# A change to a kernel

A Trainium2 kernel in Tile for eight cores. Each change is traced through the code before it is run; then its result is given, and at the end why.

## The inputs

From the reference program:

~~~python
D_MODEL = 2048
BATCH = 1
SEQ = 256
DEPTH = 1
CHUNK = 64
N_MEM = 256
MIX_WIDTH = D_MODEL
CONV_CH = MIX_WIDTH // 2
CONV_WIDTH = 31
SGU_CH = MIX_WIDTH - CONV_CH
SGU_GROUPS = 8
SGU_GROUP_DIM = SGU_CH // SGU_GROUPS
GMLP_CHUNK = 128
XA_HEADS = 4
XA_HEAD_DIM = D_MODEL // XA_HEADS
D_FF = 5632
MACARON_SCALE = 0.5
RMS_EPS = 1e-6
LN_EPS = 1e-5
kernel_name = "hybrid_conformer_conv_gmlp_macaron"
_drawn_inputs = setup_float32
def setup_float32(seed: int = 0) -> dict:
    key = jax.random.key(0)
    ks = jax.random.split(key, 32)
    L, D, F = DEPTH, D_MODEL, D_FF
    def nrm(k, shape, fan_in):
        return jax.random.normal(k, shape, jnp.float32) * (fan_in ** -0.5)
    def gain(k, shape):
        return 1.0 + 0.05 * jax.random.normal(k, shape, jnp.float32)
    def bias(k, shape, s=0.02):
        return s * jax.random.normal(k, shape, jnp.float32)
    return {
        "x": jax.random.normal(ks[0], (BATCH, SEQ, D), jnp.float32),
        "mem": jax.random.normal(ks[1], (BATCH, N_MEM, D), jnp.float32),
        "ffn1_norm": gain(ks[2], (L, D)),
        "ffn1_w_in": nrm(ks[3], (L, D, 2 * F), D),
        "ffn1_w_out": nrm(ks[4], (L, F, D), F),
        "mix_norm": gain(ks[5], (L, D)),
        "w_mix_in": nrm(ks[6], (L, D, 2 * CONV_CH + 2 * SGU_CH), D),
        "conv_w": nrm(ks[7], (L, CONV_WIDTH, CONV_CH), CONV_WIDTH),
        "conv_b": bias(ks[8], (L, CONV_CH)),
        "conv_ln_g": gain(ks[9], (L, CONV_CH)),
        "conv_ln_b": bias(ks[10], (L, CONV_CH)),
        "sgu_ln_g": gain(ks[11], (L, SGU_CH)),
        "sgu_ln_b": bias(ks[12], (L, SGU_CH)),
        "sgu_w": nrm(ks[13], (L, SGU_GROUPS, GMLP_CHUNK, GMLP_CHUNK), GMLP_CHUNK),
        "sgu_b": 1.0 + 0.1 * jax.random.normal(ks[14], (L, SGU_GROUPS, GMLP_CHUNK), jnp.float32),
        "out_norm_conv": gain(ks[15], (L, CONV_CH)),
        "out_norm_sgu": gain(ks[16], (L, SGU_CH)),
        "w_mix_out": nrm(ks[17], (L, MIX_WIDTH, D), MIX_WIDTH),
        "xattn_norm": gain(ks[18], (L, D)),
        "mem_norm": gain(ks[19], (L, D)),
        "w_q": nrm(ks[20], (L, D, D), D),
        "w_kv": nrm(ks[21], (L, D, 2 * D), D),
        "w_o": nrm(ks[22], (L, D, D), D),
        "ffn2_norm": gain(ks[23], (L, D)),
        "ffn2_w_in": nrm(ks[24], (L, D, 2 * F), D),
        "ffn2_w_out": nrm(ks[25], (L, F, D), F),
        "final_norm": gain(ks[26], (D,)),
    }
def setup_float32(seed=0):
    import zlib
    import numpy as np
    out = dict(_drawn_inputs(seed))
    spreads = {}
    factors = {'conv_b': 2.772,
     'conv_ln_b': 5.714,
     'sgu_ln_g': 3.541,
     'sgu_ln_b': 8.0,
     'xattn_norm': 8.0,
     'mem_norm': 8.0,
     'ffn2_norm': 3.941}
    for name, (base, spread) in spreads.items():
        noise = np.random.default_rng([zlib.crc32(name.encode()), seed]).standard_normal(out[name].shape)
        drawn = base * np.exp(spread * noise) if base else spread * noise
        out[name] = __import__('jax').numpy.asarray(drawn.astype(out[name].dtype))
    for name, factor in factors.items():
        out[name] = (out[name] * factor).astype(out[name].dtype)
    return out
def setup_inputs():
    return {k: jnp.asarray(v).astype(jnp.bfloat16) for k, v in setup_float32(0).items()}
~~~

## The kernel

This version passes the check below.

~~~python
from contextlib import ExitStack, contextmanager
import concourse.bass as bass
import concourse.tile as tile
from concourse import mybir
from concourse.masks import make_identity
BF = mybir.dt.bfloat16
H = mybir.dt.float16
F32 = mybir.dt.float32
I32 = mybir.dt.int32
ALU = mybir.AluOpType
ACTF = mybir.ActivationFunctionType
AX = mybir.AxisListType
GROUPS = [list(range(8))]
ALL8 = ("core_a", "core_b", "hbm")
D = 2048
KT = 16
FPC = 704
RMS_EPS = 1e-6
LN_EPS = 1e-5
def input_shard_spec():
    v = (None, ALL8)
    return {
        "ffn1_w_out": (None, ALL8, None),
        "ffn2_w_out": (None, ALL8, None),
        "mix_norm": v,
        "xattn_norm": v,
        "ffn2_norm": v,
        "final_norm": (ALL8,),
        "conv_w": (None, None, ALL8),
        "conv_b": v,
        "conv_ln_g": v,
        "conv_ln_b": v,
        "sgu_ln_g": v,
        "sgu_ln_b": v,
        "sgu_w": (None, ALL8, None, None),
        "sgu_b": (None, ALL8, None),
        "out_norm_conv": v,
        "out_norm_sgu": v,
        "w_mix_out": (None, None, ALL8),
        "w_q": (None, None, ("core_a", "core_b")),
        "w_o": (None, None, ALL8),
    }
BEHIND = {
    "rs1_0": 5,
    "e2_0": 6,
    "rs1_1": 3,
    "e3_0": 4.5,
    "e2_1": 4.5,
    "e4_0": 4.5,
    "e3_1": 3,
    "ek": 3,
    "e5_0": 3,
    "e4_1": 4.5,
    "ev": 3,
    "e6_0": 4.5,
    "e5_1": 3,
    "e7_0": 9,
    "e6_1": 4.5,
    "e7_1": 40,
}
class Plan:
    def __init__(self, dma):
        self.dma, self.on, self.gate, self.pe_end, self.end = dma, False, 0.0, 0.0, 0.0
        self.free = {"PE": 0.0, "ACT": 0.0, "DVE": 1.0, "Pool": 0.0}
        self.avail, self.arr = {}, {}
    def op(self, eng, name, args, kw):
        if not self.on:
            return
        aps = [a for a in list(args) + list(kw.values()) if hasattr(a, "shape") and hasattr(a, "name")]
        if not aps:
            return
        out = kw.get("out", aps[0])
        ins = [a for a in aps if a is not out]
        outs = [out] + [kw[k] for k in ("accum_out",) if k in kw]
        n = 1
        for d in out.shape[1:]:
            n *= d
        if eng == "PE":
            n = ins[-1].shape[-1] if name == "transpose" else n
            d = n * (0.0021 if ins[-1].dtype == F32 else 0.00052)
        elif eng == "ACT":
            d = 0.1 + n * 0.00083 + (0.09 if len(outs) > 1 else 0.0)
        elif eng == "DVE":
            if name in ("tensor_reduce", "reduce_max"):
                n = 1
                for e in ins[0].shape[1:]:
                    n *= e
            d = 0.07 + n * (0.0006 if out.dtype == H and n > 300 else 0.001)
        else:
            d = 0.55
        t = self.free[eng]
        for a in ins:
            t = max(t, self.avail.get(a.name, 0.0) + 0.13)
        t += d
        self.free[eng] = t
        for o in outs:
            self.avail[o.name] = t if eng != "PE" else t + 0.07
        if eng == "PE":
            self.pe_end = t
        self.end = max(self.end, t)
    def load(self, nm, dur):
        self.dma = max(self.dma, self.gate) + dur
        self.arr[nm] = self.dma + 1.8
    def send(self, nm, dur, src, dst):
        t = max(self.free["Pool"], self.avail.get(src.name, 0.0) + 0.1)
        self.free["Pool"] = t + 0.1
        self.gate = t + 1.0
        self.dma = max(self.dma, t + 0.5) + dur
        self.arr[nm] = self.avail[dst.name] = self.dma + 0.9
    def run(self, threads):
        live = []
        for prio, g in threads:
            wait, pe, tmin = next(g)
            live.append([tmin, prio, pe, g, None])
        now = 0.0
        while live:
            for x in live:
                if x[4] and all(n in self.arr for n in x[4]):
                    x[0], x[4] = max([x[0], now] + [self.arr[n] for n in x[4]]), None
            cand = [
                (max(x[0], self.free["PE"] if x[2] > 0.25 else 0.0), x[1], i) for i, x in enumerate(live) if not x[4]
            ]
            best = None
            for key, prio, i in sorted(cand):
                pe = live[i][2]
                if any(p < prio and live[j][2] > 0 and k < key + pe - 0.5 for k, p, j in cand if j != i):
                    continue
                best = i
                break
            if not cand:
                raise RuntimeError("the plan waits for " + repr([x[4] for x in live]))
            if best is None:
                best = min(cand)[2]
            x = live[best]
            self.end = self.pe_end = max(x[0], 0.0)
            try:
                wait, pe, tmin, *prio = next(x[3])
                now = max(now, x[0]); print("STEP prio %d key %.1f -> end %.1f pe_end %.1f" % (x[1],x[0],self.end,self.pe_end),{k:round(v,1) for k,v in self.free.items()},round(self.dma,1))
                x[0], x[2] = self.end if wait > 0.25 else self.pe_end, pe
                if isinstance(tmin, tuple):
                    x[4] = tmin
                else:
                    x[0] = max(x[0], tmin)
                if prio:
                    x[1] = prio[0]
            except StopIteration:
                live.pop(best)
class Eng:
    def __init__(self, eng, name, plan):
        self.eng, self.name, self.plan = eng, name, plan
    def __getattr__(self, attr):
        f = getattr(self.eng, attr)
        def call(*args, **kw):
            self.plan.op(self.name, attr, args, kw)
            return f(*args, **kw)
        return call
def kernel(tc, ins, outs):
    nc = tc.nc
    V, A, G, T, S = nc.vector, nc.scalar, nc.gpsimd, nc.tensor, nc.sync
    ET = mybir.EngineType
    pid_s = S.partition_id()
    pid_v = V.partition_id()
    M = Plan(14.5)
    V, A, G, T = Eng(V, "DVE", M), Eng(A, "ACT", M), Eng(G, "Pool", M), Eng(T, "PE", M)
    with ExitStack() as es:
        es.enter_context(nc.allow_non_contiguous_dma(reason="small vectors"))
        const = es.enter_context(tc.tile_pool(name="const", bufs=1))
        wpool = es.enter_context(tc.tile_pool(name="wpool", bufs=1))
        act = es.enter_context(tc.tile_pool(name="act", bufs=1))
        work = es.enter_context(tc.tile_pool(name="work", bufs=2))
        psA = es.enter_context(tc.tile_pool(name="psA", bufs=5, space=bass.MemoryType.PSUM))
        psB = es.enter_context(tc.tile_pool(name="psB", bufs=3, space=bass.MemoryType.PSUM))
        loads = []
        depth = [3]
        queue = []
        gate = [None]
        def after(i, on, why):
            tc.add_manual_dep(
                i.ins, on.ins.name, mybir.DependencyInfo(mybir.DependencyClass.Sync, mybir.DependencyReason.DATA), reason=why
            )
        def load(out, in_, nm=None):
            i = S.dma_start(out=out, in_=in_)
            if M.on:
                n = 1
                for d in in_.shape:
                    n *= d
                M.load(nm, n * 2 / 330e3 * (2 if in_.shape[-1] < 256 else 1))
            if gate[0] is not None:
                after(i, gate[0], "behind a send")
            elif len(loads) >= depth[0]:
                after(i, loads[-depth[0]], "pace loads")
            loads.append(i); print("LOAD %s %.1f" % (nm, M.dma))
            return i
        vec1 = const.tile([16, 128], BF, name="vec1")
        S.dma_start(out=vec1[:], in_=ins["ffn1_norm"][0, :].rearrange("(k p) -> k p", p=128))
        xn_t = act.tile([128, 2, D], BF, name="xn", tag="natA")
        xn = [xn_t[:, 0, :], xn_t[:, 1, :]]
        load(xn[0], ins["x"][0, 0:128, :])
        idf = const.tile([128, 128], F32, name="idf")
        make_identity(nc, idf[:])
        idb = const.tile([128, 128], BF, name="idb")
        V.tensor_copy(out=idb[:], in_=idf[:])
        idh = const.tile([128, 128], H, name="idh")
        V.tensor_copy(out=idh[:], in_=idf[:])
        onesf = const.tile([128, 128], F32, name="onesf")
        V.memset(onesf[:], 1.0)
        onesb = const.tile([128, 128], BF, name="onesb")
        V.memset(onesb[:], 1.0)
        mhalf = const.tile([128, 2], F32, name="mhalf")
        V.memset(mhalf[:], -0.5)
        zero = const.tile([128, 1], F32, name="zero")
        V.memset(zero[:], 0.0)
        oD = const.tile([128, 2], BF, name="oD")
        V.memset(oD[:, 0:1], 1.0 / D)
        V.memset(oD[:, 1:2], 1.0 / 1024)
        vecs = const.tile([64, 128], BF, name="vecs")
        V.memset(vecs[:], 0.0)
        apad = const.tile([128, 30 + 256], H, name="apad")
        V.memset(apad[:, 0:30], 0.0)
        sel = const.tile([128, 64], F32, name="sel")
        V.tensor_scalar(sel[:], idf[:, bass.ds((pid_v % 2) * 64, 64)], 512.0, None, ALU.mult)
        dummy = const.tile([128, 1], F32, name="dummy")
        SEG = [(0, 0, 256), (1, 0, 320), (0, 256, 448), (1, 320, 384)]
        OFF = [0, 256, 576, 1024]
        F0 = (0, 128, 320, 448, 576, 256)
        def ffn_loads(pre, w_in, w_out):
            wv = w_in[0].rearrange("(k p) f -> p k f", p=128)
            win, wout, todo = [], [], []
            def one_in(gu, c0, cn, off, kc):
                if len(win) <= kc:
                    win.append(wpool.tile([128, 8, 1408], BF, name=f"{pre}win{kc}", tag=f"win{kc}"))
                load(
                    win[kc][:, :, off : off + cn],
                    wv[:, kc * 8 : kc * 8 + 8, bass.ds(pid_s * FPC + (gu * 5632 + c0), cn)],
                    f"{pre}in{off}",
                )
            def one_out(k):
                kp = 128 if k < 5 else 64
                t = wpool.tile([128, D], BF, name=f"{pre}wout{k}", tag=f"wout{k}")
                if k == 5:
                    G.memset(t[64:128, :], 0.0)
                load(t[:kp, :], w_out[0, F0[k] : F0[k] + kp, :], f"{pre}out{k}")
                wout.append(t)
            for (gu, c0, cn), off in zip(SEG, OFF):
                for kc in range(2):
                    todo.append(lambda gu=gu, c0=c0, cn=cn, off=off, kc=kc: one_in(gu, c0, cn, off, kc))
            for k in range(6):
                todo.append(lambda k=k: one_out(k))
            return win, wout, todo
        win1, wout1, todo = ffn_loads("f1", ins["ffn1_w_in"], ins["ffn1_w_out"])
        todo[0]()
        todo[1]()
        load(xn[1], ins["x"][0, 128:256, :])
        for f in todo[2:]:
            f()
        xs_own = []
        for h in range(2):
            t = const.tile([128, 256], BF, name=f"xso{h}")
            S.dma_start(out=t[:], in_=ins["x"][0, h * 128 : (h + 1) * 128, bass.ds(pid_s * 256, 256)])
            xs_own.append(t)
        wmi = wpool.tile([128, KT, 4, 128], BF, name="wmi")
        wmiv = ins["w_mix_in"][0].rearrange("(k p) f -> p k f", p=128)
        def q_mi(b, c):
            load(wmi[:, c * 8 : c * 8 + 8, b, :], wmiv[:, c * 8 : c * 8 + 8, bass.ds(pid_s * 128 + b * 1024, 128)], f"wmi{b}")
        wkvv = ins["w_kv"][0].rearrange("(k p) f -> p k f", p=128)
        def get(nm, shape, tag, dt=BF):
            if nm not in w:
                w[nm] = wpool.tile(shape, dt, name=nm, tag=tag)
            return w[nm]
        def q_16(nm, tag, v, c):
            load(get(nm, [128, KT, 256], tag)[:, c * 8 : c * 8 + 8, :], v[:, c * 8 : c * 8 + 8, :], nm)
        def q_mo(b):
            v = ins["w_mix_out"][0].rearrange("(k p) f -> p k f", p=128)
            load(get(f"wmo{b}", [128, 8, 256], f"wout{4+b}")[:], v[:, b * 8 : b * 8 + 8, :], "wmo")
        def q_q(c):
            wqv = ins["w_q"][0].rearrange("(k p) f -> p k f", p=128)
            load(get(f"wq{c}", [128, 4, 512], f"wout{c}")[:], wqv[:, c * 4 : c * 4 + 4, :], "wq")
        wov = ins["w_o"][0].rearrange("(k p) f -> p k f", p=128)
        w = {}
        def two(fn, *a, need=None):
            for c in range(2):
                queue.append((need, lambda c=c: fn(*a, c)))
        def q_mem(h):
            load(memn[:, h, :], ins["mem"][0, h * 128 : (h + 1) * 128, :], f"mem{h}")
        memn = act.tile([128, 2, D], BF, name="memn", tag="natA")
        for c in range(2):
            q_mi(1, c)
        q_mem(0)
        depth[0] = 2
        q_mem(1)
        q_mi(0, 0)
        flags = set()
        queue.append((None, lambda: q_mi(0, 1)))
        two(q_mi, 3)
        two(q_16, "wk", "wk0", wkvv[:, :, bass.ds(pid_s * 256, 256)])
        two(q_mi, 2)
        two(q_mo, need="outB")
        for c in range(4):
            queue.append(("outB", lambda c=c: q_q(c)))
        two(q_16, "wv", "wk1", wkvv[:, :, bass.ds(pid_s * 256 + 2048, 256)])
        two(q_16, "wo", "wk0", wov, need="K")
        vT = const.tile([128, 64], F32, name="vT")
        row = {}
        def gcol(nm, i):
            return vT[:, row[nm] + i : row[nm] + i + 1]
        def rpow(out, ms):
            p, n = ms.shape
            G.tensor_tensor(out, ms, mhalf[0:p, 0:n], ALU.pow)
        def transpose_q(src, gT, dst, h, q):
            pt = psB.tile([128, 4, 128], BF, name="npt", tag="s")
            for j in range(4):
                T.transpose(pt[:, j, :], src[:, (q * 4 + j) * 128 : (q * 4 + j + 1) * 128], idb[:])
            if q % 2 == 0:
                gb = gT[:, q * 4 : q * 4 + 4].unsqueeze(2).to_broadcast([128, 4, 128])
                V.tensor_tensor(dst[:, q * 4 : q * 4 + 4, h * 128 : (h + 1) * 128], pt[:], gb, ALU.mult)
            else:
                for j in range(4):
                    k = q * 4 + j
                    A.activation(dst[:, k, h * 128 : (h + 1) * 128], pt[:, j, :], ACTF.Copy, scale=gT[:, k : k + 1])
        def transpose_g(src, gT, dst, h):
            for q in range(4):
                transpose_q(src, gT, dst, h, q)
        def row_ss(src, r):
            jk = work.tile([128, D], BF, name="nxs", tag="big")
            ss = work.tile([128, 1], F32, name="nss")
            A.activation(jk[:], src, ACTF.Square, scale=D**-0.5, accum_out=ss[:])
            V.tensor_scalar(ss[:], ss[:], RMS_EPS, None, ALU.add)
            rpow(r, ss[:])
        ex, sem = {}, {}
        sent = set()
        cur = [None, set(), ""]
        @contextmanager
        def phase(stream, bufs):
            for nm, (shape, tag) in bufs.items():
                ex[nm] = (wpool if tag.startswith("win") else act).tile(shape, H, name=nm, tag=tag)
            with tc.collective(
                replica_groups=GROUPS, shared_outs=[ex[n][:] for n in bufs], sems=len(bufs), stream=stream
            ) as c:
                sem.update(zip(bufs, c.sems))
                cur[:] = c, set(bufs), stream
                yield
        def send(nm, src, last, pattern, delta, n):
            ensure(nm)
            inc = cur[0].remote_dma_broadcast_einops(ex[nm][:].bitcast(I32), src.bitcast(I32), remote_sem=sem[nm], **pattern)
            cur[0].wait_inc(sem[nm], inc, acquire=[ex[nm][:]])
            M.send(nm, n * 0.00284, src, ex[nm]); print("SEND %s start %.1f arr %.1f" % (nm, M.arr[nm]-0.9-n*0.00284, M.arr[nm]))
            cur[1].discard(nm)
            if not cur[1]:
                M.arr["after " + cur[2]] = 0.0
            end = M.dma + BEHIND.get(nm, 0)
            gate[0] = last
            i = 0
            while M.dma < end - 0.8:
                j = [j for j, (need, f) in enumerate(queue) if need is None or need in flags]
                if not j:
                    break
                if i == 4:
                    gate[0] = None
                queue.pop(j[0])[1]()
                i += 1
            gate[0], M.gate = None, 0.0
        def gather(nm, src, last, delta):
            send(nm, src, last, {"repeat": "R p f -> S p R f"}, delta, src.shape[1])
        def a2a(nm, src, last, delta):
            send(nm, src, last, {"rearrange": "R p S f -> S p R f"}, delta, src.shape[2])
        def await_(*nms):
            yield (0, 0, nms)
        def in_mm(win, xk, ps, off):
            for k in range(KT):
                T.matmul(ps, win[k // 8][:, k % 8, off : off + 128], xk(k), start=(k == 0), stop=(k == KT - 1))
        def off_g(f):
            return f * 128 if f < 2 else 640 + (f - 2) * 128
        def off_u(f):
            return 256 + f * 128 if f < 2 else 1024 + (f - 2) * 128
        def new_hid():
            hid = work.tile([128, 6, 128], H, name="hid")
            V.memset(hid[64:128, 5, :], 0.0)
            return hid
        def hid_evac(hid, f, gp, up, Rb):
            n = 128 if f < 5 else 64
            g = work.tile([128, 128], F32, name="ff_g", tag="w512", bufs=8)
            V.tensor_tensor(g[:n, :], gp, Rb[:n, :], ALU.mult)
            u = work.tile([128, 128], F32, name="ff_u", tag="w512", bufs=8)
            V.tensor_tensor(u[:n, :], up, Rb[:n, :], ALU.mult)
            th = work.tile([128, 128], F32, name="ff_th", tag="w512", bufs=8)
            A.activation(th[:n, :], g[:n, :], ACTF.Tanh, scale=0.5)
            V.tensor_tensor(u[:n, :], g[:n, :], u[:n, :], ALU.mult)
            V.scalar_tensor_tensor(hid[:n, f, :], th[:n, :], 1.0, u[:n, :], ALU.add, ALU.mult)
        def ffn_tile(win, xk, Rb, hid, f):
            ps = psA.tile([128, 2, 128], F32, name="ffps", tag="a")
            if f < 5:
                in_mm(win, xk, ps[:, 0, :], off_g(f))
                in_mm(win, xk, ps[:, 1, :], off_u(f))
                hid_evac(hid, f, ps[:, 0, :], ps[:, 1, :], Rb)
            else:
                in_mm(win, xk, ps[:, 0, :], 512)
                hid_evac(hid, f, ps[64:128, 0, :], ps[0:64, 0, :], Rb)
        def out_N(wout, hid, send, q):
            ps = psA.tile([128, 512], F32, name="fops2", tag="a")
            for k in range(6):
                T.matmul(ps[:], hid[:, k, :], wout[k][:, q * 512 : q * 512 + 512], start=(k == 0), stop=(k == 5))
            return A.copy(send[:, q * 512 : q * 512 + 512], ps[:])
        def sum8(nm):
            r = ex[nm]
            t1 = work.tile([128, 4, 256], H, name="s8a", tag="w2k")
            V.tensor_tensor(t1[:], r[:, 0:4, :], r[:, 4:8, :], ALU.add)
            t2 = work.tile([128, 2, 256], H, name="s8b", tag="w1k", bufs=5)
            V.tensor_tensor(t2[:], t1[:, 0:2, :], t1[:, 2:4, :], ALU.add)
            t3 = work.tile([128, 256], F32, name="s8c", tag="w1k", bufs=5)
            V.tensor_tensor(t3[:], t2[:, 0, :], t2[:, 1, :], ALU.add)
            return t3
        def x_pay(x, gname):
            pay = work.tile([128, 258], H, name="xpay", tag="pay", bufs=3)
            sq = work.tile([128, 2, 128], BF, name="xsq", tag="w512", bufs=8)
            A.activation(sq[:], x[:], ACTF.Square)
            for c in range(2):
                V.tensor_scalar(pay[:, c * 128 : c * 128 + 128], x[:, c, :], gcol(gname, c), None, ALU.mult)
            return pay, sq
        def x_send(pay, sq, nm):
            ps = psB.tile([128, 1], F32, name="ssps", tag="s")
            for c in range(2):
                T.matmul(ps[:], sq[:, c, :], oD[:, 0:1], start=(c == 0), stop=(c == 1))
            last = V.tensor_scalar(pay[:, 256:258].bitcast(F32), ps[:], RMS_EPS / 8, None, ALU.add)
            gather(nm, pay[:], last, 0.9)
        def recv_stat(nm, c0, n):
            st = work.tile([128, n], F32, name=f"rst{n}")
            v = ex[nm][:, :, c0 : c0 + 2 * n].bitcast(F32).rearrange("p r s -> p s r")
            V.tensor_reduce(out=st[:], in_=v, axis=AX.X, op=ALU.add)
            return st
        def bcast_rows(cols, n):
            dg = work.tile([128, 2, 128], F32, name="bdg", tag="w1k", bufs=5)
            for i in range(n):
                V.tensor_scalar(dg[:, i, :], idf[:], cols[:, i : i + 1], None, ALU.mult)
            ps = psB.tile([128, 2, 128], F32, name="bps", tag="s")
            T.matmul(ps[:, 0:n, :], onesf[:], dg[:, 0:n, :], start=True, stop=True)
            return ps
        def recv_x(nm):
            st = recv_stat(nm, 256, 1)
            r = work.tile([128, 1], F32, name="rx")
            rpow(r[:], st[:])
            e = ex[nm]
            def xk(k):
                return e[:, k // 2, (k % 2) * 128 : (k % 2) * 128 + 128]
            return xk, r
        def rb_of(r):
            ps = bcast_rows(r, 1)
            Rb = work.tile([128, 128], F32, name="Rb")
            A.copy(Rb[:], ps[:, 0, :])
            return Rb
        x1, x2, x3, x3n, Rx, hid1, xres = {}, {}, {}, {}, {}, {}, {}
        xT = act.tile([128, KT, 256], H, name="xT", tag="xT")
        g1T = const.tile([128, 16], F32, name="g1T")
        gch = const.tile([128, 1], F32, name="gch")
        diag = const.tile([128, 31, 128], BF, name="diag")
        sbias = const.tile([128, 128], F32, name="sbias")
        swT = const.tile([128, 128], BF, name="swT")
        kown = const.tile([128, 4, 256], H, name="kown")
        Bt = const.tile([128, 8, 256], H, name="Bt")
        def xk1(h):
            return lambda k: xT[:, k, h * 128 : (h + 1) * 128]
        def small_loads():
            r0 = 0
            for nm, src, n in [
                ("mem", ins["mem_norm"][0, :], 16),
                ("mix", ins["mix_norm"][0, :], 2),
                ("xattn", ins["xattn_norm"][0, :], 2),
                ("ffn2", ins["ffn2_norm"][0, :], 2),
                ("gconv", ins["out_norm_conv"][0, :], 1),
                ("gsgu", ins["out_norm_sgu"][0, :], 1),
                ("slg", ins["sgu_ln_g"][0, :], 1),
            ]:
                G.dma_start(out=vecs[r0 : r0 + n, :], in_=src.rearrange("(k p) -> k p", p=128))
                row[nm] = r0
                r0 += n
            G.dma_start(out=vecs[r0 : r0 + 31, :], in_=ins["conv_w"][0, :, :])
            row["convw"] = r0
            def bload(nm, src, n):
                t = const.tile([128, n], BF, name=nm)
                G.dma_start(out=t[:], in_=src.partition_broadcast(128))
                w[nm] = t
            w["sw"] = const.tile([128, 128], BF, name="sw")
            G.dma_start(out=w["sw"][:], in_=ins["sgu_w"][0, 0, :, :])
            for nm, src in [("cb", ins["conv_b"][:, :]), ("sb", ins["sgu_b"][0, :, :])]:
                w[nm] = const.tile([128, 128], BF, name=nm)
                G.memset(w[nm][:], 0.0)
                G.dma_start(out=w[nm][0:1, :], in_=src)
            bload("clg", ins["conv_ln_g"][0, :], 128)
            bload("clb", ins["conv_ln_b"][0, :], 128)
            bload("slb", ins["sgu_ln_b"][0, :], 128)
            bload("gfin", ins["final_norm"][:], 256)
        def late_consts():
            pv = psB.tile([128, 64], BF, name="pv", tag="s")
            T.transpose(pv[:], vecs[:], idb[0:64, 0:64])
            V.tensor_copy(out=vT[:], in_=pv[:])
            V.tensor_scalar(gch[:], gcol("gconv", 0), 0.5, None, ALU.mult)
            psw = psB.tile([128, 128], BF, name="psw", tag="s")
            T.transpose(psw[:], w["sw"][:], idb[:])
            V.tensor_copy(out=swT[:], in_=psw[:])
            V.memset(swT[64:128, 0:64], 0.0)
            pb = psB.tile([128, 128], F32, name="psb", tag="s")
            T.matmul(pb[:], onesb[:], w["sb"][:], start=True, stop=False)
            T.matmul(pb[:], w["slb"][:], swT[:], start=False, stop=True)
            V.tensor_copy(out=sbias[:], in_=pb[:])
        def residuals():
            for h in range(2):
                pt = psB.tile([128, 2, 128], BF, name="xrp", tag="s")
                for c in range(2):
                    T.transpose(pt[:, c, :], xs_own[h][:, c * 128 : (c + 1) * 128], idb[:])
                t = const.tile([128, 2, 128], F32, name=f"xres{h}")
                V.tensor_copy(out=t[:], in_=pt[:])
                xres[h] = t
        def diags(a, b):
            for k in range(a, b):
                V.tensor_scalar(diag[:, k, :], idb[:], gcol("convw", k), 0.5, ALU.mult, ALU.mult)
        def ffn1_start():
            pv1 = psB.tile([128, 16], BF, name="pv1", tag="s")
            T.transpose(pv1[:], vec1[:], idb[0:16, 0:16])
            V.tensor_copy(out=g1T[:], in_=pv1[:])
            rr = work.tile([128, 2], F32, name="xrr")
            for h in range(2):
                hid1[h] = new_hid()
            ps = {}
            def gates(h, fs):
                for f in fs:
                    ps[h, f] = psA.tile([128, 2, 128], F32, name="ffps", tag="a")
                    in_mm(win1, xk1(h), ps[h, f][:, 0, :], off_g(f))
            def ups(h, fs):
                for f in fs:
                    in_mm(win1, xk1(h), ps[h, f][:, 1, :], off_u(f))
                    hid_evac(hid1[h], f, ps[h, f][:, 0, :], ps[h, f][:, 1, :], Rx[h])
            transpose_g(xn[0], g1T, xT, 0)
            row_ss(xn[0], rr[:, 0:1])
            gates(0, (0, 1))
            transpose_g(xn[1], g1T, xT, 1)
            row_ss(xn[1], rr[:, 1:2])
            small_loads()
            gates(1, (0, 1))
            for h in range(2):
                Rx[h] = rb_of(rr[:, h : h + 1])
            ups(0, (0, 1))
            ups(1, (0, 1))
            gates(0, (2, 3, 4))
            ffn_tile(win1, xk1(0), Rx[0], hid1[0], 5)
            ups(0, (2, 3, 4))
            late_consts()
        def out_first():
            snd = work.tile([128, 16, 128], H, name="rs_send", tag="big")
            ps = []
            for k in range(6):
                yield (0, 1.0, (2.0, 2.4, 3.2, 4.9, 6.6, 7.4)[k])
                if k == 0:
                    ps = [psA.tile([128, 4, 128], F32, name="fops", tag="a") for q in range(4)]
                for ct in range(16):
                    T.matmul(ps[ct // 4][:, ct % 4, :], wout1[k][:, ct * 128 : ct * 128 + 128], hid1[0][:, k, :], start=(k == 0 and ct % 4 == 0), stop=(k == 5 and ct % 4 == 3))
                diags(k * 5, min(31, k * 6 + 6) if k == 5 else k * 5 + 5)
            last = []
            for q in range(4):
                cp = A.copy if q % 2 == 0 else V.tensor_copy
                last.append(cp(snd[:, q * 4 : q * 4 + 4, :], ps[q][:]))
            a2a("rs1_0", snd[:].rearrange("p (s c) t -> p s (c t)", s=8), last[3], 0)
            yield from chain(0)
        def second():
            for f in (2, 3, 4, 5):
                yield (0, 2.0 if f < 5 else 1.0, 0)
                ffn_tile(win1, xk1(1), Rx[1], hid1[1], f)
                if f == 2:
                    residuals()
                if 2 < f < 5:
                    mem_ss(0, f * 2 - 6, f * 2 - 4)
            A.activation(dummy[:], zero[:], ACTF.Gelu)
            flags.add("inB")
            M.arr["inB"] = 0.0
            snd = work.tile([128, 16, 128], H, name="rs_send", tag="big")
            for q in range(4):
                ps = psA.tile([128, 4, 128], F32, name="fops", tag="a")
                for c in range(4):
                    yield (0, 0.4, 0)
                    for k in range(6):
                        T.matmul(ps[:, c, :], wout1[k][:, (q * 4 + c) * 128 : (q * 4 + c + 1) * 128], hid1[1][:, k, :], start=(k == 0), stop=(k == 5))
                last = A.copy(snd[:, q * 4 : q * 4 + 4, :], ps[:])
                mem_ss(1, q, q + 1)
            flags.add("outB")
            M.arr["outB"] = 0.0
            a2a("rs1_1", snd[:].rearrange("p (s c) t -> p s (c t)", s=8), last, 0)
            yield from chain(1)
        mixst = {}
        def chain(h):
            yield from await_(f"rs1_{h}")
            t3 = sum8(f"rs1_{h}")
            x = act.tile([128, 2, 128], F32, name=f"x1_{h}", tag=f"x{h}", bufs=2)
            V.scalar_tensor_tensor(x[:].rearrange("p c t -> p (c t)"), t3[:], 0.25, xres[h][:].rearrange("p c t -> p (c t)"), ALU.mult, ALU.add)
            x1[h] = x
            pay, sq = x_pay(x, "mix")
            yield (2.6, 0.1, 0)
            x_send(pay, sq, f"e2_{h}")
            yield (0, 0.5, M.arr[f"e2_{h}"])
            xk, r = recv_x(f"e2_{h}")
            pg = psA.tile([128, 2, 128], F32, name="mig", tag="a")
            for b in (1, 0):
                for k in range(KT):
                    if b == 0 and k == 12:
                        Rb = rb_of(r)
                    elif k % 4 == 0 and b + k < 17 and (b, k) != (1, 0):
                        yield (0, 0.3, 0)
                    T.matmul(pg[:, b, :], wmi[:, k, b, :], xk(k), start=(k == 0), stop=(k == KT - 1))
            t = work.tile([128, 2, 128], F32, name="mi_t", tag="w1k", bufs=5)
            for b in (1, 0):
                V.tensor_tensor(t[:, b, :], pg[:, b, :], Rb[:], ALU.mult)
            th = work.tile([128, 128], F32, name="mi_th", tag="w512", bufs=8)
            A.activation(th[:], t[:, 1, :], ACTF.Tanh, scale=0.5)
            V.scalar_tensor_tensor(apad[:, 30 + h * 128 : 30 + h * 128 + 128], th[:], 1.0, t[:, 0, :], ALU.add, ALU.mult)
            st = work.tile([128, 4], F32, name="mi_st")
            yield (1.5, 0.5, 0)
            pc = psB.tile([128, 128], F32, name="cps", tag="s")
            T.matmul(pc[:], onesb[:], w["cb"][:], start=True, stop=False)
            for k in range(31):
                if k % 8 == 7:
                    yield (0, 0.5, 0)
                T.matmul(pc[:], apad[:, h * 128 + k : h * 128 + k + 128], diag[:, k, :], start=False, stop=(k == 30))
            cs = work.tile([128, 128], F32, name="mi_cs")
            A.activation(cs[:], pc[:], ACTF.Identity, accum_out=st[:, 0:1])
            jk2 = work.tile([128, 128], F32, name="mi_jk", tag="w512", bufs=8)
            A.activation(jk2[:], cs[:], ACTF.Square, accum_out=st[:, 1:2])
            yield from await_("wmi3")
            yield (0, 0.5, M.arr["wmi3"])
            pu = psA.tile([128, 2, 128], F32, name="miu", tag="a")
            for k in range(KT):
                if k == 8:
                    yield (0, 0.5, 0)
                T.matmul(pu[:, 0, :], xk(k), wmi[:, k, 3, :], start=(k == 0), stop=(k == KT - 1))
            vs = work.tile([128, 128], F32, name="mi_vs")
            A.activation(vs[:], pu[:, 0, :], ACTF.Gelu, scale=r[:], accum_out=st[:, 2:3])
            jk = work.tile([128, 128], F32, name="mi_jk", tag="w512", bufs=8)
            last = A.activation(jk[:], vs[:], ACTF.Square, accum_out=st[:, 3:4])
            if h == 1:
                yield from await_("after p1")
            gather(f"e3_{h}", st[:].bitcast(H), last, 2.6)
            cg = work.tile([128, 128], F32, name="mi_cg", tag="w512", bufs=8)
            V.tensor_tensor(cg[:], cs[:], w["clg"][:], ALU.mult)
            yield (0, 0, M.arr[f"e3_{h}"])
            s4 = recv_stat(f"e3_{h}", 0, 4)
            mv = work.tile([128, 2, 2], F32, name="mm_mv")
            V.tensor_scalar(mv[:].rearrange("p a b -> p (a b)"), s4[:], 1.0 / 1024, None, ALU.mult)
            mu = mv[:, :, 0]
            var = work.tile([128, 2], F32, name="mm_var")
            V.scalar_tensor_tensor(var[:], mu, -1.0, mu, ALU.mult, ALU.mult)
            V.scalar_tensor_tensor(var[:], mv[:, :, 1], LN_EPS, var[:], ALU.add, ALU.add)
            rs = work.tile([128, 2], F32, name="mm_rs")
            rpow(rs[:], var[:])
            pay = work.tile([128, 260], H, name="ypay", tag="pay", bufs=3)
            vb = work.tile([128, 128], H, name="mm_vb", tag="w512", bufs=8)
            V.tensor_scalar(vb[:], vs[:], mv[:, 1, 0:1], rs[:, 1:2], ALU.subtract, ALU.mult)
            yield from await_("wmi2")
            for k in range(KT):
                if k % 8 == 0:
                    yield (0, 0.5, 0)
                T.matmul(pu[:, 1, :], wmi[:, k, 2, :], xk(k), start=(k == 0), stop=(k == KT - 1))
            us = work.tile([128, 128], F32, name="mi_us")
            V.tensor_tensor(us[:], pu[:, 1, :], Rb[:], ALU.mult)
            A.activation(us[:], us[:], ACTF.Gelu)
            yield (0, 0, 0)
            nm_ = work.tile([128, 1], F32, name="mm_nm")
            V.scalar_tensor_tensor(nm_[:], mv[:, 0, 0:1], -1.0, rs[:, 0:1], ALU.mult, ALU.mult)
            z = work.tile([128, 128], F32, name="mm_z", tag="w512", bufs=8)
            V.scalar_tensor_tensor(z[:], w["clg"][:], nm_[:], w["clb"][:], ALU.mult, ALU.add)
            V.scalar_tensor_tensor(z[:], cg[:], rs[:, 0:1], z[:], ALU.mult, ALU.add)
            th = work.tile([128, 128], F32, name="mm_th", tag="w512", bufs=8)
            A.activation(th[:], z[:], ACTF.Tanh, scale=0.5)
            y2 = work.tile([128, 128], H, name="mm_y2", tag="w512", bufs=8)
            V.scalar_tensor_tensor(y2[:], th[:], 1.0, z[:], ALU.add, ALU.mult)
            sst = work.tile([128, 2], F32, name="mm_ss")
            jk = work.tile([128, 128], F32, name="mi_jk", tag="w512", bufs=8)
            A.activation(jk[:], y2[:], ACTF.Square, scale=0.5 / 32, accum_out=sst[:, 0:1])
            yield (0, 0.2, 0)
            pm = psB.tile([128, 128], F32, name="mmps", tag="s")
            T.matmul(pm[:], vb[:], swT[:], start=True, stop=True)
            yb = work.tile([128, 128], F32, name="mm_yb", tag="w512", bufs=8)
            V.scalar_tensor_tensor(yb[:], pm[:], gcol("slg", 0), sbias[:], ALU.mult, ALU.add)
            V.tensor_tensor(yb[:], yb[:], us[:], ALU.mult)
            sq = work.tile([128, 128], BF, name="mm_sq", tag="w512", bufs=8)
            A.activation(sq[:], yb[:], ACTF.Square)
            if h == 1:
                A.activation(dummy[:], zero[:], ACTF.Exp)
            V.tensor_scalar(pay[:, 128:256], yb[:], gcol("gsgu", 0), None, ALU.mult)
            yield (2.2, 0.2, 0)
            pss = psB.tile([128, 1], F32, name="ssps", tag="s")
            T.matmul(pss[:], sq[:], oD[:, 1:2], start=True, stop=True)
            pt = psB.tile([128, 128], H, name="mmpt", tag="s")
            T.transpose(pt[:], y2[:], idh[:])
            V.tensor_scalar(pay[:, 0:128], pt[:], gch[:], None, ALU.mult)
            V.tensor_copy(out=sst[:, 1:2], in_=pss[:])
            last = V.tensor_scalar(pay[:, 256:260].bitcast(F32), sst[:], RMS_EPS / 8, None, ALU.add)
            gather(f"e4_{h}", pay[:], last, 1.4)
            yield from await_("wmo")
            yield (0, 0.5, max(M.arr[f"e4_{h}"], M.arr["wmo"]))
            e = ex[f"e4_{h}"]
            st = recv_stat(f"e4_{h}", 256, 2)
            r = work.tile([128, 2], F32, name="mo_r")
            rpow(r[:], st[:])
            ps = psA.tile([128, 2, 2, 128], F32, name="mops", tag="a")
            x = act.tile([128, 2, 128], F32, name=f"x2_{h}", tag=f"x{h}", bufs=2)
            t = work.tile([128, 2, 2, 128], F32, name="mo_t", tag="w2k")
            for b in range(2):
                for c in range(2):
                    if c + b:
                        yield (0, 0.5, 0)
                    for R in range(8):
                        T.matmul(ps[:, b, c, :], w[f"wmo{b}"][:, R, c * 128 : c * 128 + 128], e[:, R, b * 128 : b * 128 + 128], start=(R == 0), stop=(R == 7))
                    if (c, b) == (0, 1):
                        pb = bcast_rows(r, 2)
                        Rb = work.tile([128, 2, 128], F32, name="mo_Rb", tag="w1k", bufs=5)
                        A.copy(Rb[:], pb[:])
            for b in range(2):
                V.tensor_tensor(t[:, b], ps[:, b], Rb[:, b : b + 1, :].to_broadcast([128, 2, 128]), ALU.mult)
            V.tensor_tensor(x[:], x1[h][:], t[:, 0], ALU.add)
            V.tensor_tensor(x[:], x[:], t[:, 1], ALU.add)
            x2[h] = x
            pay, sq = x_pay(x, "xattn")
            yield (3.6, 0.1, ("after p1",))
            x_send(pay, sq, f"e5_{h}")
            yield from await_("wq")
            yield (0.5, 0.5, max(M.arr[f"e5_{h}"] + 0.5, M.arr["wq"]))
            nm = f"e5_{h}"
            e = ex[nm]
            xq = work.tile([128, KT, 64], H, name="xq", tag="w2k")
            src = e[:, :, 0:256].rearrange("p r (j t) -> p r j t", j=2)
            for j in range(2):
                V.tensor_copy(out=xq[:].rearrange("p (r j) t -> p r j t", j=2)[:, :, j, :], in_=src[:, :, j, bass.ds((pid_v % 2) * 64, 64)])
            st = recv_stat(nm, 256, 1)
            psq = psA.tile([128, 4, 64], F32, name="atq", tag="a")
            for dt in range(4):
                if dt:
                    yield (0, 0.5, 0)
                for k in range(KT):
                    flags.add(f"q{h}")
                    T.matmul(psq[:, dt, :], w[f"wq{k // 4}"][:, k % 4, dt * 128 : dt * 128 + 128], xq[:, k, :], start=(k == 0), stop=(k == KT - 1))
            ps1 = psB.tile([64, 1], F32, name="atp1", tag="s")
            T.matmul(ps1[:], sel[:], st[:], start=True, stop=True)
            qT = work.tile([128, 4, 64], H, name="qT", tag="w512", bufs=8)
            V.tensor_copy(out=qT[:], in_=psq[:])
            r = work.tile([64, 1], F32, name="at_r")
            V.tensor_copy(out=r[:], in_=ps1[:])
            rpow(r[:], r[:])
            yield from await_("ek")
            yield (0.6, 0.4, M.arr["ek"])
            pss = psB.tile([64, 256], F32, name="atps", tag="s")
            for dt in range(4):
                T.matmul(pss[:], qT[:, dt, :], kown[:, dt, :], start=(dt == 0), stop=(dt == 3))
            mx = work.tile([64, 1], F32, name="at_mx")
            V.reduce_max(out=mx[:], in_=pss[:], axis=AX.X)
            nb = work.tile([64, 1], F32, name="at_nb")
            V.tensor_scalar(nb[:], mx[:], r[:], -1.0, ALU.mult, ALU.mult)
            ee = work.tile([64, 256], F32, name="at_e", tag="w1k", bufs=5)
            sm = work.tile([64, 1], F32, name="at_sm")
            A.activation(ee[:], pss[:], ACTF.Exp, bias=nb[:], scale=r[:], accum_out=sm[:])
            rc = work.tile([64, 1], F32, name="at_rc")
            V.reciprocal(out=rc[:], in_=sm[:])
            P = work.tile([64, 256], H, name="at_P", tag="w512", bufs=8)
            V.tensor_scalar(P[:], ee[:], rc[:], None, ALU.mult)
            yield (2.3, 0.2, 0)
            pt = psB.tile([128, 2, 64], H, name="atpt", tag="s")
            for mt in range(2):
                T.transpose(pt[:, mt, :], P[:, mt * 128 : mt * 128 + 128], idh[0:64, 0:64])
            pay = work.tile([128, 128], H, name="ppay", tag="pay", bufs=3)
            last = V.tensor_copy(out=pay[:], in_=pt[:].rearrange("p a b -> p (a b)"))
            gather(f"e6_{h}", pay[:], last, 1.0)
            yield (0, 1.1, M.arr[f"e6_{h}"])
            if h == 0:
                yield from await_("B")
            e = ex[f"e6_{h}"][:].rearrange("p (hh tq) (mt t) -> p hh tq mt t", tq=2, mt=2)
            ps = psA.tile([128, 2, 128], F32, name="aops", tag="a")
            for c in range(2):
                i = 0
                for hh in range(4):
                    for mt in range(2):
                        T.matmul(ps[:, c, :], Bt[:, hh * 2 + mt, c * 128 : c * 128 + 128], e[:, hh, :, mt, :], start=(i == 0), stop=(i == 7))
                        i += 1
            x = act.tile([128, 2, 128], F32, name=f"x3_{h}", tag=f"x{h}", bufs=2)
            V.tensor_tensor(x[:], ps[:], x2[h][:], ALU.add)
            x3[h] = x
            pay, sq = x_pay(x, "ffn2")
            yield (1.2, 0.2, ("after p2",) if h == 1 else 0)
            x_send(pay, sq, f"e7_{h}")
            pt = psB.tile([128, 2, 128], F32, name="x3p", tag="s")
            for c in range(2):
                T.transpose(pt[:, c, :], x[:, c, :], idf[:])
            t = act.tile([128, 256], F32, name=f"x3n_{h}")
            A.copy(t[:], pt[:].rearrange("p c t -> p (c t)"))
            x3n[h] = t
            yield (0, 0.1, M.arr[f"e7_{h}"] + 0.3, 5 + h)
            xk, r = recv_x(f"e7_{h}")
            hid = new_hid()
            for f in (0, 1, 5, 2, 3, 4):
                need = f"f2in{256 if f < 2 else 576 if f == 5 else 1024}"
                yield from await_(need)
                if f == 0:
                    Rb2 = rb_of(r)
                ps = psA.tile([128, 2, 128], F32, name="ffps", tag="a")
                for i in range(2 if f < 5 else 1):
                    off = 512 if f == 5 else (off_g, off_u)[i](f)
                    for k in range(KT):
                        if k % 8 == 0:
                            yield (0, 0.5, 0)
                        T.matmul(ps[:, i, :], win2[k // 8][:, k % 8, off : off + 128], xk(k), start=(k == 0), stop=(k == KT - 1))
                if f < 5:
                    hid_evac(hid, f, ps[:, 0, :], ps[:, 1, :], Rb2)
                else:
                    hid_evac(hid, f, ps[64:128, 0, :], ps[0:64, 0, :], Rb2)
            snd = work.tile([128, D], H, name="rs_send", tag="big")
            for q in range(4):
                yield from await_("f2out5")
                yield (0.2, 1.6, M.arr["f2out5"])
                last = out_N(wout2, hid, snd, q)
            yield (0, 0, 0)
            a2a(f"rs2_{h}", snd[:].rearrange("p (s c) -> p s c", s=8), last, 1.1)
            yield (0, 0, M.arr[f"rs2_{h}"])
            t3 = sum8(f"rs2_{h}")
            x4 = work.tile([128, 256], F32, name="x4", tag="w1k", bufs=5)
            V.scalar_tensor_tensor(x4[:], t3[:], 0.25, x3n[h][:], ALU.mult, ALU.add)
            pay = work.tile([128, 258], H, name="fpay", tag="pay", bufs=3)
            jk = work.tile([128, 256], BF, name="fjk", tag="w512", bufs=8)
            ss = work.tile([128, 1], F32, name="fss")
            A.activation(jk[:], x4[:], ACTF.Square, scale=D**-0.5, accum_out=ss[:])
            V.tensor_tensor(pay[:, 0:256], x4[:], w["gfin"][:], ALU.mult)
            last = V.tensor_scalar(pay[:, 256:258].bitcast(F32), ss[:], RMS_EPS / 8, None, ALU.add)
            gather(f"e9_{h}", pay[:], last, 3.0)
            yield (0, 0, M.arr[f"e9_{h}"])
            st = recv_stat(f"e9_{h}", 256, 1)
            r = work.tile([128, 1], F32, name="fr")
            rpow(r[:], st[:])
            o = work.tile([128, 8, 256], BF, name="fo", tag="big")
            V.tensor_scalar(o[:], ex[f"e9_{h}"][:, :, 0:256], r[:], None, ALU.mult)
            S.dma_start(out=outs[0][0, h * 128 : (h + 1) * 128, :], in_=o[:].rearrange("p r c -> p (r c)"))
        def kv_mm(wk_, ps, dt, c):
            for k in range(c * 4, c * 4 + 4):
                T.matmul(ps[:, dt, :], wk_[:, k, dt * 128 : dt * 128 + 128], w["memT"][:, k, :], start=(k == 0), stop=(k == KT - 1))
        msm = const.tile([128, 2, 4], F32, name="msm")
        def mem_ss(h, a, b):
            for q in range(a, b):
                jk = work.tile([128, 512], BF, name="msq", tag="w1k", bufs=5)
                A.activation(jk[:], memn[:, h, q * 512 : q * 512 + 512], ACTF.Square, scale=D**-0.5, accum_out=msm[:, h, q : q + 1])
        def memory():
            yield (0, 0, 13.0)
            yield from await_("inB")
            memT = act.tile([128, KT, 256], H, name="memT", tag="xT")
            w["memT"] = memT
            w["rm"] = work.tile([128, 2], F32, name="mrr")
            for q in range(8):
                if q == 4:
                    yield from await_("mem1")
                yield (0, 0.3, 0)
                transpose_q(memn[:, q // 4, :], vT[:, row["mem"] : row["mem"] + 16], memT, q // 4, q % 4)
            yield from await_("outB")
            V.tensor_reduce(out=w["rm"][:], in_=msm[:], axis=AX.X, op=ALU.add)
            V.tensor_scalar(w["rm"][:], w["rm"][:], RMS_EPS, None, ALU.add)
            rpow(w["rm"][:], w["rm"][:])
            yield (1.0, 0.5, 0)
            pb = bcast_rows(w["rm"], 2)
            w["Rm"] = Rm = work.tile([128, 256], F32, name="Rm", tag="Rm", bufs=1)
            A.copy(Rm[:], pb[:].rearrange("p a t -> p (a t)"))
            M.arr["Rm"] = 0.0
            yield from await_("wk")
            yield from kv(0)
            yield from await_("ek")
            h2 = (pid_v // 2) * 2
            V.tensor_copy(out=kown[:].rearrange("p (a b) m -> p a (b m)", a=2), in_=ex["ek"][:, bass.ds(h2, 2), :])
            flags.add("K2")
        def values():
            yield (0, 0, 16.0)
            yield from await_("wv", "Rm")
            yield from kv(1)
            yield from make_B()
        def kv(b):
            for b, nm in [((0, "ek"), (1, "ev"))[b]]:
                ps = psA.tile([128, 2, 256], F32, name="kvps", tag="a")
                for dt in range(2):
                    for c in range(4):
                        yield (0, 0.53, 0)
                        kv_mm(w["wk"] if b == 0 else w["wv"], ps, dt, c)
                flags.add("KV"[b])
                t = work.tile([128, 2, 256], H, name="kvt")
                last = V.tensor_tensor(t[:], ps[:], w["Rm"][:].unsqueeze(1).to_broadcast([128, 2, 256]), ALU.mult)
                yield from await_("after p1")
                gather(nm, t[:].rearrange("p d m -> p (d m)"), last, 1.3)
        def make_B():
            yield from await_("ev", "wo")
            yield (0, 1.0, max(M.arr["ev"], M.arr["wo"]))
            vall = ex["ev"][:].rearrange("p r (d m) -> p r d m", d=2)
            for hh in range(4):
                ps = psA.tile([128, 2, 256], F32, name="Bps", tag="a")
                for mt in range(2):
                    i = 0
                    for R in (2 * hh, 2 * hh + 1):
                        for dt in range(2):
                            T.matmul(ps[:, mt, :], vall[:, R, dt, mt * 128 : mt * 128 + 128], w["wo"][:, R * 2 + dt, :], start=(i == 0), stop=(i == 3))
                            i += 1
                A.copy(Bt[:, hh * 2 : hh * 2 + 2, :], ps[:])
                if hh < 3:
                    yield (0, 1.0, 0)
            M.arr["B"] = M.end
            flags.add("B")
        SCHED = [
            ("p1", {
                "rs1_0": ([128, 8, 256], "s0"),
                "rs1_1": ([128, 8, 256], "s1"),
                "e2_0": ([128, 8, 258], "s2"),
                "e2_1": ([128, 8, 258], "s3"),
                "e3_0": ([128, 8, 8], "t0"),
                "e4_0": ([128, 8, 260], "s4"),
            }),
            ("p2", {
                "e3_1": ([128, 8, 8], "t1"),
                "ek": ([128, 8, 512], "natA"),
                "ev": ([128, 8, 512], "win1"),
                "e5_0": ([128, 8, 258], "s5"),
                "e4_1": ([128, 8, 260], "s0"),
                "e6_0": ([128, 8, 128], "u0"),
                "e5_1": ([128, 8, 258], "s1"),
                "e7_0": ([128, 8, 258], "s2"),
                "e6_1": ([128, 8, 128], "u1"),
            }),
            ("p3", {
                "e7_1": ([128, 8, 258], "s3"),
                "rs2_0": ([128, 8, 256], "s4"),
                "e9_0": ([128, 8, 258], "s5"),
                "rs2_1": ([128, 8, 256], "s0"),
                "e9_1": ([128, 8, 258], "s1"),
            }),
        ]
        open_ctx = []
        def ensure(nm):
            while nm not in ex:
                if open_ctx:
                    open_ctx.pop().__exit__(None, None, None)
                stream, bufs = SCHED.pop(0)
                c = phase(stream, bufs)
                c.__enter__()
                open_ctx.append(c)
        win2, wout2, todo2 = ffn_loads("f2", ins["ffn2_w_in"], ins["ffn2_w_out"])
        queue += [(("inB", "B")[i % 2], f) for i, f in enumerate(todo2[:8])] + [("q1", f) for f in todo2[8:]]
        with tc.manual_schedule():
            ffn1_start()
            M.arr["mem1"], M.on = 13.6, True
            M.run([(0, out_first()), (2, second()), (3, memory()), (4, values())])
            open_ctx.pop().__exit__(None, None, None)
~~~

## The check

Each version is built for the chip and then run in the instruction-level simulator with its race detector on. The run must end, and the outputs must be finite and agree with the reference within bounds. A version can fail by a data race, a semaphore race, a deadlock, NaN or inf, wrong values, a read of memory that it has not written, or a refusal by the build. The simulator fills memory that was never written with NaN and refuses most reads of bytes that still belong to an earlier tile. Tile gives a tile its slot at its first write; tiles of one tag take their slots in the order in which the code first writes them, while other ready work may be reordered; a deadlock over slots is found when the kernel is built.

## Change 1, to the kernel above

~~~diff
--- before.py
+++ after.py
@@ -941,5 +941,5 @@
         with tc.manual_schedule():
             ffn1_start()
             M.arr["mem1"], M.on = 13.6, True
-            M.run([(0, out_first()), (2, second()), (3, memory()), (4, values())])
+            M.run([(0, out_first()), (2, second()), (3, memory()), (1.5, values())])
             open_ctx.pop().__exit__(None, None, None)
~~~

### Trace

1. The diff has one hunk. In the list given to `M.run`, `values()` moves from priority 4 to 1.5. No buffer, bank, semaphore, tag, shape or index is edited. What can change is the order in which the four generators emit code. That order touches `psA`/`psB` slots, `kvps`, `kvt`, `Bps`, the sends in `p1` and `p2`, and the queue of loads.

2. Where does the number act? `sorted(cand)` orders by `(key, prio, i)`, and a step is skipped if a lower number whose own `pe` is above 0 has `k < key + pe - 0.5`. Steps with `pe` above 0.25 take `key = max(x[0], free["PE"])`, so ties are common when PE is busy. `values()` now wins ties against `second()` with `chain(1)` (2) and `memory()` (3). It still loses to `out_first()` with `chain(0)` (0). For `kv`, pe is 0.53, a margin of 0.03; for `make_B`, pe is 1.0, a margin of 0.5.

3. Can `values()` run before its inputs exist? After `yield (0, 0, 16.0)` it has `yield from await_("wv", "Rm")`. `M.arr["Rm"]` is set only after `A.copy(Rm[:], ...)` is emitted, and `memT` is complete before that. Priority cannot pass an await, since `x[4]` keeps a thread out of `cand`.

4. Could it see only half of `wv`? `M.load` sets `arr["wv"]` at the first of two chunks. Each chunk costs 262144*2/330e3 = 1.59. Each send issues loads while `M.dma < end - 0.8`: `rs1_0` (5) takes 3: wmi0, wmi3, wmi3. `e2_0` (6) takes 4: wk, wk, wmi2, wmi2. `rs1_1` (3) takes the two wmo chunks. `e3_0` and `e2_1` (4.5 each) take 3 apiece: wq0 to wq2, then wq3, wv, wv. Both counts are 3, so swapping those two sends leaves the `wv` pair together. None of this depends on `values()`, which is still waiting.

5. Can `wo` split? It needs flag `K`, is first in the remaining queue, and every send listed in `BEHIND` takes at least two such chunks: with 3, the second load starts at about 1.59 to 2.07, below 2.2. Flags do not change inside a send. If `values()` overtakes `memory()`, `K` comes later, but `ek` is sent after `flags.add("KV"[b])`, so its own send can issue `wo`. No circular wait of the plan follows.

6. Could `ev` now open `p2` too soon? `kv` has `yield from await_("after p1")` before `gather`. That name is set when the last of `p1` is sent, `e4_0` and `e2_1` included. At the opening, `natA` was last read by transposes of `memn` emitted before `Rm`. `s0`, `s1` and `s2` held `rs1_0`, `rs1_1` and `e2_0`, whose readers precede `e2_0`, `e2_1` and `e4_0`. `win1` was last read in `second()` before its output products. All these readers lie earlier in the code.

7. Does an earlier `B` endanger `ev` in `win1`? The `kc=1` loads of `f2` need `"B"`, which is added after all sixteen-product groups of `make_B`. Those read `vall`, so the new `win1` tile is first written behind all readers. `wo` itself replaces `wk` only after `K`, behind the last `kv(0)` product.

8. PSUM slots: `psA` has 5. When `values()` is active, the four `fops` of `out_first()` are closed. Held across yields are at most one tile for each chain (`pg`, `pu`, `mops`, `atq` or `ffps`), one `kvps` for `memory()`, and one `kvps` for `values()`; `Bps` is closed within its step. That makes 4. In `psB`, only `pc` spans yields, two at most of 3. `kvt` has two buffers and two users.

9. SBUF tags: `values()` uses none of `w512`, `w1k`, `w2k` or `pay`, but shifts the chains. In `w2k` (2) each chain holds one of `xq`, `mo_t` or `s8a`; two chains fill it exactly. `pay` (3) holds one per chain. No excess appears.

10. Could `rs2_0` close `p2` with `e6_1` unsent, since it has no await of its own? `chain(0)` first drops to priority 5 and runs its second FFN, then awaits `f2out5`. That load needs `q1` and about 26 of queued loading. `values()` delays `chain(1)` by at most about 8 of modelled time, while the FFN alone is longer. After `q1` the rest of the query, the `sel` product, the await of `ek`, the scores, the softmax and two transposes precede `e6_1`.

11. The modelled order differs but data dependencies are tracked by Tile. The riskiest new access is the earlier `ev` write into `win1`, closed by `await_("after p1")` and by flag `B` for its successor. The forecast is a pass, with some doubt over an unplanned order of sends.

Verdict before the run: it passes the check (chance of passing: 85 in 100).

### Result

The version read memory that it had not written, or went out of bounds.

~~~text
concourse.bass_interp.WorkerFailure: Worker process crashed during simulation: 1 (exit code 1), 2 (exit code 1), 3 (exit code 1), 4 (exit code 1), 5 (exit code 1), 6 (exit code 1), 7 (exit code 1)
Worker 1 raised RuntimeError: Attempt to read data for sbuf tensor kown_189 (id: 39) accessed memory that's uninitialized
(The other workers' errors are in this exception's `raised`, and on stderr.)
~~~

## Trying a fix

Worker 1 reports an uninitialized read of `kown_189` (id 39); workers 1 to 7 exit with code 1. Only `memory()` writes `kown`, by the copy after `await_("ek")`. Each chain awaits the same name, then reads `kown` in the `pss` products. Nothing requires the copy to be emitted first. At a common key `M.arr["ek"]`, `chain(0)` (0) beats `memory()` (3), both at the await and at the following step. The edited 1.5 lets `values()` delay `memory()` and `ek`, so likely a chain already waits when `ek` is sent. A repair can publish a name after the copy and await it at the reader, as `Rm` does; another priority would leave the order to planned times and ties. `chain(1)` likewise reads `Bt` without awaiting `B`, so both chains should await it.

~~~diff
--- before.py
+++ after.py
@@ -742,6 +742,6 @@
             V.tensor_copy(out=r[:], in_=ps1[:])
             rpow(r[:], r[:])
-            yield from await_("ek")
-            yield (0.6, 0.4, M.arr["ek"])
+            yield from await_("kown")
+            yield (0.6, 0.4, M.arr["kown"])
             pss = psB.tile([64, 256], F32, name="atps", tag="s")
             for dt in range(4):
@@ -766,6 +766,5 @@
             gather(f"e6_{h}", pay[:], last, 1.0)
             yield (0, 1.1, M.arr[f"e6_{h}"])
-            if h == 0:
-                yield from await_("B")
+            yield from await_("B")
             e = ex[f"e6_{h}"][:].rearrange("p (hh tq) (mt t) -> p hh tq mt t", tq=2, mt=2)
             ps = psA.tile([128, 2, 128], F32, name="aops", tag="a")
@@ -865,4 +864,5 @@
             h2 = (pid_v // 2) * 2
             V.tensor_copy(out=kown[:].rearrange("p (a b) m -> p a (b m)", a=2), in_=ex["ek"][:, bass.ds(h2, 2), :])
+            M.arr["kown"] = M.end
             flags.add("K2")
         def values():
~~~

No `pss` product can now be emitted before the copy into `kown`, and neither chain can read `Bt` before `make_B` ends. `memory()` and `values()` wait for nothing that a chain sends after these awaits, so no circle arises, and a waiting chain holds no PSUM tile. No space is added. The remaining risk is the shifted order of sends: loads are issued only behind sends, and `e6_1` must still precede `rs2_0`. Chance of passing: 84 in 100.

The patched version passed the check.

The run confirms the patched version, which was not run on a chip. Awaiting `kown` cures the fault and keeps 1.5; it gives up a query-to-scores step before the copy's modelled end. The `Bt` hunk, not tested alone, is not proven. "at the following step" holds only if PE is free by then. "loads are issued only behind sends" is true of `queue` alone. `chain(1)` also reads `apad` columns of `chain(0)` without an await.

## Why change 1 failed

Emission order decides, as the code shows: Tile can only make a read wait for a write already traced. A shared await on an earlier event does not order the two threads it releases. Before the change, planned times alone got the copy emitted first, since at equal keys either chain comes before `memory()`; `flags.add("K2")` follows it, but nothing reads that flag.

A chip would be harmed: attention scores would use whatever those SBUF bytes held.

The trace in hindsight. No step visited `kown`. Step 3 asked only whether the inputs of `values()` existed and never asked whether delaying `memory()` could put its write behind another thread's read. Step 5 came closest, with "If `values()` overtakes `memory()`, `K` comes later", but followed only the loads.

Step 11's "data dependencies are tracked by Tile" is no protection here: a read traced before its writer has no dependency on it. Step 2 had the sort by `(key, prio, i)` and did not apply it to two threads parked on `await_("ek")`.

The same unguarded pair stood in the first kernel, and its margin there is not printed. The patched version orders the pair by a name of its own.

Step 7's "sixteen-product groups" is a miscount, since each group in `make_B` has four products; its conclusion about `B` stands.

To carry over. When priorities of generators that emit instructions change, list each tile written by one and read by another, and check that the reader awaits a name set after the write is emitted, or that something else in the code keeps it behind that write. A shared wait on an earlier event, as with `ek` and `kown`, leaves their order to planned times and ties.
